# A change to a kernel

A Trainium2 kernel in raw Bass. Each change is traced through the code before it is run; then its result is given, and at the end why.

## The inputs

From the reference program:

~~~python
D_MODEL = 2048
BATCH = 1
SEQ = 256
DEPTH = 2
N_HEADS = 32
HEAD_DIM = 64
SWA_KV_HEADS = 4
SWA_WINDOW = 128
Q_BLOCK = 128
NSA_KV_HEADS = 4
CMP_LEN = 32
CMP_STRIDE = 16
CMP_HIDDEN = 512
SEL_LEN = 64
SEL_TOPK = 16
NSA_WINDOW = 512
D_FF = 5632
CONV_WIDTH = 3
RMS_EPS = 1e-6
MASK_VALUE = -1e30
FORCE_VALUE = 1e30
N_MIXERS = 2
N_SWA_LAYERS = (DEPTH + 1) // 2
N_NSA_LAYERS = DEPTH // 2
SWA_IN = N_HEADS * HEAD_DIM + 2 * SWA_KV_HEADS * HEAD_DIM
NSA_IN = N_HEADS * HEAD_DIM + 6 * NSA_KV_HEADS * HEAD_DIM + 3 * N_HEADS
F32 = jnp.float32
kernel_name = 'hybrid_swa_sink_nsa_convffn'
_drawn_inputs = setup_inputs
def setup_inputs(seed: int = 0) -> dict:
    key = jax.random.key(seed)
    ks = iter(jax.random.split(key, 32))
    def rnd(shape, scale):
        return jax.random.normal(next(ks), shape, jnp.float32) * scale
    HD = N_HEADS * HEAD_DIM
    return {
        'x': rnd((BATCH, SEQ, D_MODEL), 1.0),
        'norm_g': 1.0 + rnd((DEPTH, 4, D_MODEL), 0.02),
        'swa_w_in': rnd((N_SWA_LAYERS, D_MODEL, SWA_IN), D_MODEL ** -0.5),
        'swa_b_in': rnd((N_SWA_LAYERS, SWA_IN), 0.02),
        'swa_sinks': rnd((N_SWA_LAYERS, N_HEADS), 0.5),
        'swa_w_o': rnd((N_SWA_LAYERS, HD, D_MODEL), HD ** -0.5),
        'swa_b_o': rnd((N_SWA_LAYERS, D_MODEL), 0.02),
        'nsa_w_in': rnd((N_NSA_LAYERS, D_MODEL, NSA_IN), D_MODEL ** -0.5),
        'nsa_cmp_pe': rnd((N_NSA_LAYERS, 2, CMP_LEN, HEAD_DIM), 0.1),
        'nsa_cmp_w1': rnd((N_NSA_LAYERS, 2, CMP_LEN * HEAD_DIM, CMP_HIDDEN), (CMP_LEN * HEAD_DIM) ** -0.5),
        'nsa_cmp_b1': rnd((N_NSA_LAYERS, 2, CMP_HIDDEN), 0.02),
        'nsa_cmp_w2': rnd((N_NSA_LAYERS, 2, CMP_HIDDEN, HEAD_DIM), CMP_HIDDEN ** -0.5),
        'nsa_cmp_b2': rnd((N_NSA_LAYERS, 2, HEAD_DIM), 0.02),
        'nsa_w_o': rnd((N_NSA_LAYERS, HD, D_MODEL), HD ** -0.5),
        'ffn_w_gate': rnd((DEPTH, D_MODEL, D_FF), D_MODEL ** -0.5),
        'ffn_w_up': rnd((DEPTH, D_MODEL, D_FF), D_MODEL ** -0.5),
        'ffn_conv_w': rnd((DEPTH, CONV_WIDTH, D_FF), CONV_WIDTH ** -0.5),
        'ffn_conv_b': rnd((DEPTH, D_FF), 0.02),
        'ffn_w_down': rnd((DEPTH, D_FF, D_MODEL), D_FF ** -0.5),
    }
def setup_inputs(seed=0):
    import zlib
    import numpy as np
    out = dict(_drawn_inputs(seed))
    spreads = {}
    factors = {'nsa_cmp_b1': 6.862, 'nsa_cmp_b2': 4.131, 'ffn_conv_b': 3.557}
    for name, (base, spread) in spreads.items():
        noise = np.random.default_rng([zlib.crc32(name.encode()), seed]).standard_normal(out[name].shape)
        drawn = base * np.exp(spread * noise) if base else spread * noise
        out[name] = jnp.asarray(drawn.astype(out[name].dtype))
    for name, factor in factors.items():
        out[name] = (out[name] * factor).astype(out[name].dtype)
    return out
~~~

## The kernel

This version passes the check below. Parts that the changes do not touch are left out, as marked.

~~~python
from contextlib import ExitStack
import numpy as np
import concourse.bass as bass
from concourse import mybir
F32 = mybir.dt.float32
F32R = mybir.dt.float32r
ALU = mybir.AluOpType
ACT = mybir.ActivationFunctionType
P = 128
S = 256
D = 2048
F = 5632
HD = 64
NH = 32
GROUPS = 4
HPG = NH // GROUPS
# ... lines 17 to 19 left out
UT = UNIT // P
# ... lines 21 to 27 left out
WINDOW = 128
CMP_LEN, CMP_STRIDE = 32, 16
# ... lines 30 to 34 left out
TT = S // P
NP = 16
# ... lines 37 to 45 left out
BLOCKS = 16
LAG = 2
FIRST_SLOT = 3
COMPRESSED, COMPRESSED_TURNED = -1, -2
# ... lines 50 to 55 stand in the diff
    longer = min(max(u - DN0, 0), 4) + min(max(u - DN1, 0), 4)
    return CH * u + (CHF - CH) * longer
CHUNKS = first_chunk(UNITS)
MIXED_AT = first_chunk(KS1)
# ... lines 60 to 65 left out
def halves_before(u):
    without = [b for base in (O0, DN0, O1, DN1) for b in range(base, base + 4)]
    without += [b for base in (Q0, Q1) for b in range(base, base + GROUPS)]
# ... lines 69 to 74 left out
def attention_pairs(layer):
    if layer == 0:
        return [(2 * n, 2 * n + 1) for n in range(HPG // 2)]
    return [(0,)] + [(2 * n + 1, 2 * n + 2) for n in range(HPG)]
def pair_steps():
# ... lines 80 to 82 left out
    at = [[[] for _ in range(slots)] for _ in range(GROUPS - 1)] + [[[] for _ in range(LAST_SLOT + 1)]]
# ... lines 84 to 92 left out
def block_steps():
    unit = CH * UT
    at = [unit * g + o for g in range(GROUPS - 1) for o in (8, 16, 24, 32)]
# ... lines 96 to 116 left out
def block_pairs(b):
    first = (2 * HPG // 2 + 1) * (b // 4) + 1 + 2 * (b % 4)
    return (first, first + 1)
# ... lines 120 to 126 left out
def build_program(nc, x, gains, stream, b_in, b_o, sinks, conv, pe, b1, w2, b2k, b2v, w_gates, out):
    with ExitStack() as ctx:
        def sb(name, shape, dt=F32, c=ctx):
            return c.enter_context(nc.sbuf_tensor(name, [P] + shape if isinstance(shape, list) else shape, dt))
        def sem(name):
            return ctx.enter_context(nc.semaphore(name))
        sets = [ctx.enter_context(nc.psum_tensor(f"set{i}", [P, UT, 512], F32)) for i in range(2)]
        ps_scores = [[sets[1][:, 0, :], sets[1][:, 1, :]], [sets[0][:, 2, :], sets[0][:, 3, :]]]
        ps_turned = sets[1][:, 2, :]
        ps_o = sets[1][:, 3, :]
        norm_banks = [sets[0], sets[1], sets[0], sets[1], sets[1]]
        raw = sb("raw", [RING, CW])
        whi = sb("whi", [RING, CW], F32R)
        wlo = sb("wlo", [RING, CW], F32R)
        x_sb = sb("x_sb", [CH, TT, FC])
        with ExitStack() as c:
# ... lines 143 to 148 stand in the diff
        fold = sb("fold", [HD])
        diag = sb("diag", [TT, P])
        rnorm = sb("rnorm", [S])
        g_sb = sb("g_sb", [8, KT])
# ... lines 153 to 188 left out
        with ExitStack() as c:
# ... lines 190 to 202 left out
            with ExitStack() as c2:
                z_sb = sb("z_sb", [UNIT], F32, c2)
            sb("hold_q", [UT * S], F32, c)
            with ExitStack() as c2:
                k_raw = sb("k_raw", [2, 2, S], F32, c2)
                v_raw = sb("v_raw", [2, 2, S], F32, c2)
            with ExitStack() as c2:
                scored = sb("scored", [2, 2, CAUSAL], F32, c2)
# ... lines 211 to 213 left out
            kc_all = sb("kc_all", [GROUPS * 2 * NP], F32, c)
            vc_all = sb("vc_all", [HD], F32, c)
            with ExitStack() as c2:
                repeat = sb("repeat", [GROUPS, HPG, NP], F32, c2)
            with ExitStack() as c2:
# ... lines 219 to 224 stand in the diff
            bias_c = sb("bias_c", [TT, HPG, NP], F32, c)
            with ExitStack() as c2:
                probs = sb("probs", [2, 2, 2, CAUSAL], F32, c2)
            with ExitStack() as c2:
                wg_raw = sb("wg_raw", [KT, 96], F32, c2)
# ... lines 230 to 236 left out
            low_c = sb("low_c", [TT, HPG], F32, c)
            sum_c = sb("sum_c", [TT, HPG], F32, c)
            with ExitStack() as c2:
                cmp_h = sb("cmp_h", [2, UT, GROUPS * NC], F32, c2)
# ... lines 241 to 249 stand in the diff
        raw_in = [sem(f"raw_in{i}") for i in range(RING)]
        hi_ready, lo_ready, chunk_used = sem("hi_ready"), sem("lo_ready"), sem("chunk_used")
        raw_first, hi_first, lo_first = sem("raw_first"), sem("hi_first"), sem("lo_first")
        h_hi_first, h_first = sem("h_hi_first"), sem("h_first")
# ... lines 254 to 272 left out
        total_ready, recip_ready, probs_ready = sem("total_ready"), sem("recip_ready"), sem("probs_ready")
        probs_turned, turned_copied = sem("probs_turned"), sem("turned_copied")
        o_ready, o_hi_ready, o_read = sem("o_ready"), sem("o_hi_ready"), sem("o_read")
# ... lines 276 to 283 left out
        gate_turned, q_first = sem("gate_turned"), sem("q_first")
        cmp_probs = sem("cmp_probs")
        vc_rep_done, vc_done = sem("vc_rep_done"), sem("vc_done")
        cmp_scored, cmp_copied = sem("cmp_scored"), sem("cmp_copied")
# ... lines 288 to 293 stand in the diff
        diag_part = sem("diag_part")
        N_CONST = 9
        def items_before(layer, g=0):
            return (0 if layer == 0 else GROUPS * HPG) + g * len(attention_items(layer))
        def bias_before(layer):
            return 0 if layer == 0 else HPG + 3 * HPG
# ... lines 300 to 305 left out
        def group_pair(layer, m):
            return divmod(m, len(attention_pairs(layer)))
# ... lines 308 to 314 left out
        def items_through(layer, m):
            return item(layer, m, -1) + 1
        def scaled_item(layer, m, h):
            g, n = group_pair(layer, m)
            return item(layer, m, h) if layer == 0 else item(layer, m, h) - (g + 1)
# ... lines 320 to 331 left out
        def set_of(u):
# ... lines 333 to 336 left out
            base = next(b for b in (DN1, FF1, O1, DN0, FF0, O0) if u >= b)
# ... lines 338 to 396 left out
        def _(pool):
# ... lines 398 to 401 left out
            nc.gpsimd.affine_select(out=ident[:], in_=ident[:], compare_op=ALU.not_equal, fill=1.0, base=0,
                                    pattern=[[-1, P]], channel_multiplier=1).then_inc(filled, 1)
            pool.wait_ge(filled, 4)
            nc.gpsimd.tensor_tensor(fold[:], ident[:, 0:HD], ident[:, HD:P], ALU.add).then_inc(filled, 1)
            pool_sem = [0]
            made = sem("made")
            def step(ins):
                pool_sem[0] += 1
                ins.then_inc(made, 1)
                pool.wait_ge(made, pool_sem[0])
            def causal(t, window):
                step(nc.gpsimd.affine_select(out=t[:, 0:P], in_=t[:, 0:P], compare_op=ALU.is_ge, fill=FAR,
                                             base=0, pattern=[[-1, P]], channel_multiplier=1))
                last = nc.gpsimd.affine_select(out=t[:, P:], in_=t[:, P:], compare_op=ALU.is_ge, fill=FAR,
                                               base=P, pattern=[[-1, S]], channel_multiplier=1)
                if window:
                    step(last)
                    last = nc.gpsimd.affine_select(out=t[:, P:], in_=t[:, P:], compare_op=ALU.is_ge, fill=FAR,
                                                   base=WINDOW - 1 - P, pattern=[[1, S]], channel_multiplier=-1)
                return last
            def bias_tables(layer):
# ... lines 423 to 430 left out
                if layer == 1:
                    step(nc.gpsimd.iota(dist[:, 0:2 * NP].rearrange("p (t n) -> p t n", t=TT),
                                        pattern=[[P, TT], [-CMP_STRIDE, NP]], base=1 - CMP_LEN, channel_multiplier=1,
                                        allow_small_or_imprecise_dtypes=True))
                    for i in range(HPG):
                        slope = float(np.exp2(np.float32(-8.0 * (i + 1) / NH)))
                        step(nc.gpsimd.tensor_scalar(bias_c[:, :, i, :], dist[:, 0:2 * NP].rearrange("p (t n) -> p t n", t=TT),
                                                     slope, 1.0, ALU.mult, ALU.mult))
                    nc.gpsimd.affine_select(out=bias_c[:], in_=bias_c[:], compare_op=ALU.is_ge, fill=FAR, base=1 - CMP_LEN,
                                            pattern=[[P, TT], [0, HPG], [-CMP_STRIDE, NP]],
                                            channel_multiplier=1).then_inc(bias_ready, 1)
                    step(nc.gpsimd.memset(kc_all[:], 0.0))
                    step(nc.gpsimd.memset(repeat[:], 0.0))
                    for g in range(GROUPS):
                        step(nc.gpsimd.tensor_copy(repeat[0:GROUPS * NC, g, :, 0:NC],
                                                   ident[0:GROUPS * NC, g * NC:(g + 1) * NC].unsqueeze(1).to_broadcast(
                                                       [GROUPS * NC, HPG, NC])))
# ... lines 448 to 466 stand in the diff
                    nc.gpsimd.memset(blocks[0][:, :, :, GROUPS * NC:HD].bitcast(F32), 0.0).then_inc(pads_ready, 1)
                    nc.gpsimd.memset(blocks[1][:, :, :, GROUPS * NC:HD].bitcast(F32), 0.0).then_inc(pads_ready, 1)
                else:
                    pool.wait_ge(chunk_used, 2)
                bias_tables(layer)
# ... lines 472 to 478 stand in the diff
                    if kind == "cmp":
                        return
                    b, n = block_of(layer, m)
                    pool.wait_ge(recip_ready, items_through(layer, m))
                    pool.sem_inc(passed_pool, 1)
                    ends = (0, P, CAUSAL)
                    for h, s in enumerate(pair_heads(layer, m)):
                        i, kind = attention_items(layer)[s]
                        if kind == "swa":
                            e = probs[:, b % 2, n, h, :]
                            nc.gpsimd.tensor_tensor(e[:, P:S], e[:, P:S], e[:, S:CAUSAL], ALU.add).then_inc(rows_merged, 1)
                            nc.gpsimd.tensor_scalar(e[:, 0:P], e[:, 0:P], recip[:, n, h, 0:1], 1.0, ALU.mult, ALU.mult)
                            pool.wait_ge(rows_merged, 2 * m + h + 1)
                            nc.gpsimd.tensor_scalar(e[:, P:S], e[:, P:S], recip[:, n, h, 1:2], 1.0, ALU.mult,
                                                    ALU.mult).then_inc(probs_ready, 1)
# ... lines 494 to 499 left out
                        ins.then_inc(probs_ready, 1)
                def mask_turned(m):
                    n = m % 2
                    pool.wait_ge(turned_copied, items_through(layer, m))
                    nc.gpsimd.affine_select(out=turned[:, n, :, S:CAUSAL], in_=turned[:, n, :, P:S], compare_op=ALU.is_ge,
                                            fill=0.0, base=0, pattern=[[0, 2], [1, P]],
                                            channel_multiplier=-1).then_inc(turned_masked, 1)
                def next_bias(m):
                    g = group_pair(layer, m)[0]
                    if g == GROUPS - 1:
                        return
                    for h, s in enumerate(pair_heads(layer, m)):
# ... lines 512 to 515 left out
                        pool.sem_inc(passed_pool, 1)
                        t = bias_c[:].rearrange("p a b n -> p (a b n)") if kind == "cmp" else bias[:, i, :]
                        nc.gpsimd.tensor_scalar(t, t, 0.25, 1.0, ALU.mult, ALU.mult).then_inc(bias_ready, 1)
                for m in range(PAIRS[layer]):
                    normalize(m)
# ... lines 521 to 528 stand in the diff
                pool.wait_ge(chunk_used, first_chunk(ff))
                nc.gpsimd.tensor_copy(cw[:].rearrange("p a b -> p (a b)"), conv_sb[:, layer, 0, :]).then_inc(cw_ready, 1)
                with pool.Fori(1, NF) as f:
                    pool.wait_ge(conv_step, f * 3 + layer * 3 * NF)
                    nc.gpsimd.tensor_copy(cw[:].rearrange("p a b -> p (a b)"),
                                          conv_sb[:, layer, f, :]).then_inc(cw_ready, 1)
        @block.tensor
        def _(pe):
            mm = nc.tensor.matmul
            def chunk(c, last_c, g, slot, u, rhs, width, kt0, at, tile_before=None, spread=0, low_ready=0):
                w = width
                for j in range(CK):
# ... lines 541 to 548 left out
                    if first and low_ready:
                        pe.wait_ge(lo_ready, g + 1)
                        for t in range(UT):
                            if t >= CK and set_of(u) == 0:
                                pe.wait_ge(evacuated, UT * (u - 1) + CK * (t - 1))
                            elif at is not None:
                                pe.wait_ge(evacuated, at + t)
# ... lines 556 to 575 left out
                    for t in range(UT + 1):
                        if t < UT:
                            if tile_before and t % CK == 0:
                                tile_before(c * UT + j * CK + t // CK)
                            if c == 0 and j == 0 and at is not None:
                                pe.wait_ge(evacuated, at + t)
# ... lines 582 to 596 left out
            def unit(u, source, lp=None, width=S, waits=None, tile_before=None, after_chunk=None, spread=0, low_ready=0):
# ... lines 598 to 600 left out
                at = None if v is None else more_e + (UT * v + 1)
# ... lines 602 to 609 left out
            def token_chunk(u, k, source, c, g, tile_before=None):
# ... lines 611 to 615 left out
                for m, (j, t, i) in enumerate(turns):
# ... lines 617 to 624 left out
                    part = slice(S * (i == 2) + t * P, S * (i == 2) + (t + 1) * P)
# ... lines 626 to 744 left out
            def attention(layer, host):
                items = attention_items(layer)
                q0 = (Q0, Q1)[layer]
                if layer == 0:
                    at = pair_steps()[host]
# ... lines 750 to 781 left out
                def turn(m, h):
# ... lines 783 to 785 left out
                    if pair_item(layer, m)[1] == "cmp":
                        pe.wait_ge(cmp_probs, group_pair(layer, m)[0] + 1)
                        for t in range(TT):
                            ins = nc.tensor.transpose(ps_turned[:, t * P:(t + 1) * P],
                                                      probs_c[:, t].rearrange("p a n -> p (a n)"), ident[:])
                    else:
                        pe.wait_ge(probs_ready, scaled_item(layer, m, h) + 1)
                        b, n = block_of(layer, m)
                        e = probs[:, b % 2, n, h, :]
                        for t in range(3 if layer == 1 else TT):
                            ins = nc.tensor.transpose(ps_turned[:, t * P:(t + 1) * P], e[:, t * P:(t + 1) * P], ident[:])
                    ins.then_inc(probs_turned, 1)
                def outputs(m, n):
                    i, kind = pair_item(layer, m)
                    g = group_pair(layer, m)[0]
                    p = i // 2
                    pe.wait_ge(turned_copied, items_through(layer, m))
# ... lines 803 to 813 stand in the diff
                    if kind == "swa":
                        pe.wait_ge(o_read, m // 2 * 2)
                    o = ps_o[:, 0:S] if layer == 1 else ps_o[:, m % 2 * S:(m % 2 + 1) * S]
                    v = v_nat[:, 1 if kind == "win" else 0, :, g * HD:(g + 1) * HD]
                    for h in range(2):
                        mm(o[h * HD:(h + 1) * HD, 0:S], v[:, 0, :], turned[:, n, h, 0:S], start=starts, stop=False)
                    for h in range(2):
                        ins = mm(o[h * HD:(h + 1) * HD, P:S], v[:, 1, :], turned[:, n, h, S:CAUSAL], start=False,
                                 stop=kind == "swa")
# ... lines 823 to 834 stand in the diff
                            scores(m, 0)
                        if h == 0 and m % 2 == 0 and m >= LAG + 2:
                            outputs(m - LAG - 2, 0)
                            outputs(m - LAG - 1, 1)
                        if LAG <= m < PAIRS[layer] + LAG:
                            turn(m - LAG, h)
                def blocks_before(tile):
                    for b, k in scoring[tile]:
# ... lines 843 to 846 left out
                        if b < BLOCKS and k in (0, 2):
                            pairs = block_pairs(b)
                            last_group = group_pair(layer, pairs[0])[0] == GROUPS - 1
# ... lines 850 to 899 left out
            def compressed_keys_and_values():
# ... lines 901 to 914 left out
                mm(o, ones[0:1, 0:GROUPS * NC], b2v_sb[0:1, :], start=False, stop=True).then_inc(vc_done, 1)
            def repeat_values():
                pe.wait_ge(vc_ready, 1)
                pe.wait_ge(cmp_made, 1)
# ... lines 919 to 1015 left out
        def _(act):
            A = nc.scalar.activation
            def split(g0, more=0, turn=0):
# ... lines 1019 to 1022 left out
                A(whi[:, slot, :], raw[:, slot, :], ACT.Copy).then_inc(hi_ready, 1)
            def loop_terms(lp):
                return (lp[0] * lp[1], lp[0] * (lp[1] // RING * 16), lp[0] * lp[2]) if lp else (0, 0, 0)
            def unit_first_half(u, lp=None, bias_of=None, scale=1.0, width=S, by_tile=False):
# ... lines 1027 to 1029 left out
                if bias_of is None:
                    if scale == 1.0 and not by_tile:
                        A(half[:, st, :, 0:width], sets[st][:, :, 0:width], ACT.Copy).then_inc(half_ready, UT)
                    else:
                        for t in range(UT):
                            A(half[:, st, t, :], sets[st][:, t, 0:S], ACT.Copy, scale=scale).then_inc(half_ready, 1)
# ... lines 1036 to 1053 left out
            def take_root(k):
                act.wait_ge(total_sq, k + 1)
                A(root[:], sq_total[:], ACT.Sqrt, bias=eps[:], scale=1.0 / D).then_inc(root_ready, 1)
# ... lines 1057 to 1090 left out
            def bias_kv(which):
                act.wait_ge(summed, which + 1)
                t = (k_raw, v_raw)[which]
                for f in range(2):
                    b = 16 + 2 * which + f
                    A(t[:, 0, f, :], t[:, 0, f, :], ACT.Identity, bias=b_in_sb[:, b:b + 1]).then_inc(kv_biased, 1)
            def split_first():
                for j in range(CK):
                    act.wait_ge((raw_first, raw_in[0])[j], 16)
                    A(whi[:, 0, j * UNIT:(j + 1) * UNIT], raw[:, 0, j * UNIT:(j + 1) * UNIT],
                      ACT.Copy).then_inc((hi_first, hi_ready)[j], 1)
# ... lines 1102 to 1136 left out
            def y_evac(u, n, k):
                biased = O0 <= u < O0 + 4
                def evac():
                    for t in range(TT):
# ... lines 1141 to 1150 left out
                        A(dst, src, ACT.Square, accum_out=sq_y[:, t, k:k + 1]).then_inc(y_squared, 1)
                        if k == 3:
                            act.wait_ge(y_squared, 8 * n + 7 + t)
                            act.wait_ge(y_part_ready, n + 1)
                            A(root[:, t:t + 1], sq_y[:, t, 3:4], ACT.Sqrt, bias=y_part[:, t:t + 1],
                              scale=1.0 / D).then_inc(y_root, 1)
                return evac
            def attention(layer, host):
                if layer == 0:
                    at = pair_steps()[host]
                else:
                    scoring, raising, turning = [steps[host] for steps in block_steps()]
                def copy_turned(m, h):
# ... lines 1164 to 1171 stand in the diff
                    if layer == 1 and b > 0:
                        act.wait_ge(o_ready, items_through(layer, block_pairs(b - 1)[1]))
                    if layer == 0 and m >= 2:
                        act.wait_ge(o_ready, items_through(layer, m - 2))
                    wide = S if layer == 0 else CAUSAL
                    A(turned[:, n, h, 0:wide], ps_turned[:, 0:wide], ACT.Copy).then_inc(turned_copied, 1)
# ... lines 1178 to 1183 stand in the diff
                    i, kind = attention_items(layer)[attention_pairs(layer)[n][h]]
                    if kind == "cmp":
                        act.wait_ge(cmp_step, g * 6 + 3)
                        A(probs_c[:], probs_c[:], ACT.Exp, scale=-1.0).then_inc(exp_ready, 1)
# ... lines 1188 to 1191 left out
                    for t in range(TT):
                        cols = slice(ends[t], ends[t + 1])
                        ins = A(probs[:, pair_block % 2, b, h, cols], scored[:, b, h, cols], ACT.Exp, bias=neg_max[:, b, h, t:t + 1],
                                scale=-1.0, accum_out=sums[:, b, h, t:t + 1])
                    if kind == "swa":
                        ins = A(sink_e[:, b, h, :], neg_max[:, b, h, :], ACT.Exp,
                                bias=sinks_sb[:, g * HPG + i:g * HPG + i + 1])
                    ins.then_inc(exp_ready, 1)
                def pair_high(m):
                    g = group_pair(layer, m)[0]
                    p = pair_item(layer, m)[0] // 2
                    act.wait_ge(o_ready, items_through(layer, m))
                    A(os_[:, g * 4 + p, 0:S], ps_o[:, 0:S], ACT.Copy).then_inc(o_hi_ready, 1)
                def twin_high(m):
                    act.wait_ge(o_ready, items_through(layer, m + 1))
                    A(os_[:, m:m + 2, 0:S], ps_o[:].rearrange("p (a s) -> p a s", a=2), ACT.Copy).then_inc(o_hi_ready, 2)
# ... lines 1208 to 1250 left out
            for layer in range(2):
# ... lines 1252 to 1254 left out
                else:
                    prenorm(2, 4, KC1)
                    def kc_evac():
                        act.dma_start(wg_raw[:], w_gates).then_inc(late_in, 16)
                        act.dma_start(w2k_sb[:, :, 0:HD], w2[:, 0]).then_inc(late_in, 16)
                        act.dma_start(w2k_sb[:, :, HD:P], w2[:, 0]).then_inc(late_in, 16)
# ... lines 1261 to 1263 left out
                def block_high(n):
                    act.wait_ge(block_built, n + 1)
                    A(blocks[n][:, :, 0, 0:GROUPS * NC], block_f[:], ACT.Copy).then_inc(block_hi, 1)
                def gate_weights_high():
                    act.wait_ge(late_in, 64)
                    A(wg_split[:, :, 0, :], wg_raw[:], ACT.Copy).then_inc(wg_hi, 1)
                def copy_z(n):
# ... lines 1271 to 1275 left out
                    A(z_sb[:], sets[1][:, 3 * n, :], ACT.Copy).then_inc(z_ready, 1)
                def copy_gates():
                    act.wait_ge(gate_dot, 1)
                    A(gate_t[0:96, :], sets[1][0:96, 1, 0:S], ACT.Copy).then_inc(gate_half, 1)
# ... lines 1280 to 1287 left out
                def copy_values():
                    for w in range(2):
                        act.wait_ge(v_turned, 2 + w)
                        A(v_nat[:, w].rearrange("p a b -> p (a b)"), sets[1][:, 1 - w, :], ACT.Copy).then_inc(v_ready, 1)
                def after_values():
                    if layer == 0:
                        act.wait_ge(v_turned, 1)
                        A(v_nat[:, 0].rearrange("p a b -> p (a b)"), sets[1][:, 0, :], ACT.Copy).then_inc(v_ready, 1)
# ... lines 1296 to 1300 left out
                    act.wait_ge(cmp_made, 1)
# ... lines 1302 to 1308 left out
                    A(vc_all[0:GROUPS * NC, :], ps_o[0:GROUPS * NC, 0:HD], ACT.Copy).then_inc(vc_ready, 1)
# ... lines 1310 to 1317 left out
                def copy_repeated():
                    act.wait_ge(vc_rep_done, 1)
                    A(vc_rep[:, 0, :], sets[1][:, 0, 0:GROUPS * HD], ACT.Copy).then_inc(vc_rep_hi, 1)
# ... lines 1321 to 1366 left out
                def ffn_pair(ff, lp, f, first=False):
# ... lines 1368 to 1373 left out
                    A(gate[:], gate[:], ACT.Silu).then_inc(gate_ready, 1)
# ... lines 1375 to 1379 left out
                    A(hid[:, bass.ds(f * UT, UT), 0:S], gate[:], ACT.Copy).then_inc(hid_hi, 1)
# ... lines 1381 to 1388 left out
            for c in range(CH):
                act.wait_ge(x_turned, CH * 4 + c + 1)
                for part in [slice(0, CK)] if c < CH - 1 else [slice(0, 1), slice(1, 2)]:
                    A(out_f[:, c * CK + part.start:c * CK + part.stop, :],
                      norm_banks[4][:, c % UT, part.start * S:part.stop * S].rearrange("p (a s) -> p a s", s=S),
                      ACT.Copy).then_inc(out_ready, 1)
        @block.vector
        def _(dve):
# ... lines 1397 to 1427 left out
            def token_sum(squares, squared, value):
                dve.wait_ge(squared, value)
                V.tensor_reduce(sq_total[:], squares[:], mybir.AxisListType.X, ALU.add).then_inc(total_sq, 1)
# ... lines 1431 to 1437 left out
            def part_of_y(n):
                V.tensor_reduce(y_part[:], sq_y[:, :, 0:3], mybir.AxisListType.X, ALU.add).then_inc(y_part_sum, 1)
                dve.wait_ge(y_part_sum, n + 1)
                V.tensor_scalar(y_part[:], y_part[:], 1.0 / D, EPS, ALU.mult, ALU.add).then_inc(y_part_ready, 1)
# ... lines 1442 to 1503 left out
            def after_q0_split(c):
# ... lines 1505 to 1510 left out
                if c == RING + 3:
                    dve.wait_ge(const_in, 16 * N_CONST)
                    V.tensor_scalar(b_q[:], b_in_sb[:, 0:16], -HD ** -0.5, None, ALU.mult).then_inc(prepared, 1)
                    V.tensor_scalar(neg_sinks[:], sinks_sb[:], -1.0, None, ALU.mult).then_inc(prepared, 1)
# ... lines 1515 to 1522 left out
            def scale_y(u, n, k, t):
                cols = slice(k * UNIT, (k + 1) * UNIT)
                gain = gain_rows[:, cols].rearrange("p (a f) -> p a f", a=CK)
                part = y[:, CK * k:CK * (k + 1), t, :]
                dve.wait_ge(y_squared, 8 * n + 2 * k + t + 1)
                if O0 <= u < O0 + 4:
                    V.tensor_tensor(part, part, gain, ALU.mult).then_inc(y_scaled, 1)
                    return
                V.tensor_tensor(part, sets[0][:, CK * (k % 2) + t, :].rearrange("p (a f) -> p a f", a=CK), gain,
                                ALU.mult).then_inc(evacuated, CK)
            def y_evac(u, n, k):
                def evac():
# ... lines 1535 to 1538 left out
                    if O0 <= u < O0 + 4:
                        bias_row = bo_rows[:, k * UNIT:(k + 1) * UNIT].rearrange("p (a f) -> p a f", a=CK)
                        for t in range(TT):
                            dve.wait_ge(y_first if t == 0 else chunk_used, 4 * n + k + 1 if t == 0 else end_of(u))
                            V.tensor_tensor(y[:, CK * k:CK * (k + 1), t, :],
                                            sets[0][:, CK * (k % 2) + t, :].rearrange("p (a f) -> p a f", a=CK), bias_row,
                                            ALU.add).then_inc(evacuated, CK)
# ... lines 1546 to 1555 left out
            def norms(n, u_last, gain, u=None):
# ... lines 1557 to 1566 left out
                if u is None:
                    for t in range(TT):
                        inverse_of_y(n, t)
                        V.tensor_scalar(diag[:, t, :], ident[:], r_token[:, t:t + 1], None, ALU.mult).then_inc(diag_part, 1)
# ... lines 1571 to 1579 left out
                for t in range(TT):
                    inverse_of_y(n, t)
                    V.scalar_tensor_tensor(x_sb[:, 0, t, 0:P], y[:, 0, t, 0:P], r_token[:, t:t + 1], x_sb[:, 0, t, 0:P],
                                           ALU.mult, ALU.add).then_inc(x_half, 1)
# ... lines 1584 to 1611 left out
            def times_r(u, t, k):
                dve.wait_ge(evacuated, UT * (u + 1))
                V.tensor_tensor(t, t, row_of_r(t.shape[1]), ALU.mult).then_inc(summed, 1)
                dve.wait_ge(summed, k)
            def attention(layer, host):
                if layer == 0:
                    at = pair_steps()[host]
                else:
                    scoring = block_steps()[0][host]
                def add_bias(m, h):
# ... lines 1622 to 1626 left out
                    if kind == "cmp":
# ... lines 1628 to 1630 left out
                        V.tensor_tensor(flat, ps_scores[0][0][:, 0:TT * HPG * NP], bias_c[:].rearrange("p a b n -> p (a b n)"),
                                        ALU.add).then_inc(scores_read, 1)
# ... lines 1633 to 1649 left out
                def reciprocals(m):
                    g = group_pair(layer, m)[0]
                    i, kind = pair_item(layer, m)
                    dve.wait_ge(exp_ready, items_through(layer, m))
                    if kind == "cmp":
                        V.tensor_reduce(sum_c[:], probs_c[:], mybir.AxisListType.X, ALU.add).then_inc(cmp_step, 1)
# ... lines 1656 to 1659 left out
                        dve.wait_ge(recip_ready, items_through(layer, m))
                        gates_c = gates[:].rearrange("p t (h k) -> p t h k", k=3)[:, :, g * HPG:(g + 1) * HPG, 0]
                        V.tensor_tensor(sum_c[:], sum_c[:], gates_c, ALU.mult).then_inc(cmp_step, 1)
                        dve.wait_ge(cmp_step, g * 6 + 6)
                        V.tensor_tensor(probs_c[:], probs_c[:], sum_c[:].unsqueeze(3).to_broadcast([P, TT, HPG, NP]),
                                        ALU.mult).then_inc(cmp_probs, 1)
                        return
                    pair_block, b = block_of(layer, m)
                    if layer == 1 and pair_block > 0:
                        dve.wait_ge(probs_ready, scaled_item(layer, block_pairs(pair_block - 1)[b], -1) + 1)
                    if layer == 0 and m >= 2:
                        dve.wait_ge(probs_ready, scaled_item(layer, m - 2, -1) + 1)
                    tot = sums
                    if kind == "swa":
                        V.tensor_tensor(total[:, b], sums[:, b], sink_e[:, b], ALU.add).then_inc(total_ready, 2)
                        tot = total
                        dve.wait_ge(total_ready, g * HPG + (i + 2))
                    V.reciprocal(recip[:, b].rearrange("p a b -> p (a b)"),
# ... lines 1678 to 1684 stand in the diff
                    p = pair_item(layer, m)[0] // 2
                    dve.wait_ge(o_hi_ready, 16 * layer + 4 * g + (p + 1))
                    at_pair = os_[:, g * 4 + p, :]
                    V.tensor_tensor(at_pair[:, S:2 * S], ps_o[:, 0:S], at_pair[:, 0:S].bitcast(F32),
                                    ALU.subtract).then_inc(o_read, 1)
                def twin_low(m):
                    dve.wait_ge(o_hi_ready, m + 2)
                    V.tensor_tensor(os_[:, m:m + 2, S:2 * S], ps_o[:].rearrange("p (a s) -> p a s", a=2),
                                    os_[:, m:m + 2, 0:S].bitcast(F32), ALU.subtract).then_inc(o_read, 2)
                def pairs_step(tile):
                    for m, h in at[tile]:
# ... lines 1696 to 1758 left out
            for layer in range(2):
# ... lines 1760 to 1777 left out
                def read_kv(n):
                    dve.wait_ge(chunk_used, used_up((KS1, KW1)[n]))
                    for k, t in enumerate((k_raw, v_raw)):
                        V.tensor_tensor(t[:, n], sets[0][:, 2 * n + k, :].rearrange("p (f s) -> p f s", f=2), row_of_r(2),
                                        ALU.mult).then_inc(evacuated, 2)
                    dve.wait_ge(evacuated, UT * ((KS1, KW1)[n] + 1))
                    dve.sem_inc(summed, 1)
                def sum_gates():
                    dve.wait_ge(gate_half, 1)
                    V.tensor_tensor(gate_t[0:96, :], gate_t[0:96, :], sets[1][0:96, 1, S:2 * S], ALU.add).then_inc(gate_summed, 1)
                    dve.wait_ge(gate_summed, 1)
                    V.tensor_tensor(gate_t[0:96, :], gate_t[0:96, :], rnorm[0:96, :], ALU.mult).then_inc(gate_scaled, 1)
                def invert_gates():
                    dve.wait_ge(gate_exp, 1)
                    V.tensor_scalar(gates[:], gates[:], 1.0, None, ALU.add).then_inc(gate_plus, 1)
# ... lines 1793 to 1798 left out
                def q_evac(u):
                    g = u - q0
                    for half_unit in range(2):
# ... lines 1802 to 1809 left out
                        V.scalar_tensor_tensor(qg[:, 2 * half_unit:2 * half_unit + 2, :],
                                               bank.rearrange("p (t s) -> p t s", t=2), -HD ** -0.5, row_of_r(2),
                                               ALU.mult, ALU.mult).then_inc(evacuated if layer == 1 else q_scaled, 2)
# ... lines 1813 to 1850 left out
                def ffn_pair(ff, lp, f, first=False):
# ... lines 1852 to 1862 left out
                    V.tensor_tensor(gate_in[:, :, 2:], gate_in[:, :, 2:], row_of_r(UT), ALU.mult).then_inc(ffn_scaled, 1)
# ... lines 1864 to 1884 left out
                    V.tensor_tensor(up[:, :, 2:], up[:, :, 2:], row_of_r(UT), ALU.mult).then_inc(ffn_scaled, 1)
                    dve.wait_ge(ffn_scaled, scaled + 2)
                    dve.wait_ge(gate_ready, f + (NF * layer + 1))
                    V.tensor_tensor(gate[:], gate[:], up[:, :, 2:], ALU.mult).then_inc(hid_f, 1)
# ... lines 1889 to 1909 left out
    for layer in range(2):
# ... lines 1911 to 1945 left out
~~~

## The check

Each version is built for the chip and then run in the instruction-level simulator with its race detector on. The run must end, and the outputs must be finite and agree with the reference within bounds. A version can fail by a data race, a semaphore race, a deadlock, NaN or inf, wrong values, a read of memory that it has not written, or a refusal by the build. The simulator fills memory that was never written with NaN and refuses most reads of bytes that still belong to an earlier tile.

## Change 1, to the kernel above

~~~diff
--- before.py
+++ after.py
@@ -50,6 +50,9 @@
 LAST_SLOT = 47
 PAIR_ORDER = [(0, c) for c in range(5)] + [(1, 0), (0, 5)] + [(1, c) for c in range(1, 6)] + [(0, 6), (0, 7), (1, 6), (1, 7)]
 IDLE_PRODUCTS = (4, 3)
+PAIR_ROWS = 2 * NP
+STACK_ROWS = 3 * PAIR_ROWS
+STACK_AFTER = {3: (0,), 5: (1,), 7: (2, 3)}
 FIRST_PRODUCTS = 10
 OUT_PARTS = [(0, 4, 2), (4, 8, 4), (8, 12, 6), (12, 14, 7), (14, 15, 8), (15, 16, 9)]
 def first_chunk(u):
@@ -143,6 +146,7 @@
             half = sb("half", [2, UT, S], F32, c)
         with ExitStack() as c:
             turned = sb("turned", [2, 2, CAUSAL], F32, c)
+            vc_g = sb("vc_g", [GROUPS, 2, HD], F32R, c)
         sb("hold_half", [2 * UT * S])
         ones = sb("ones", [P])
         ident = sb("ident", [P])
@@ -219,6 +223,7 @@
                 vc_rep = sb("vc_rep", [2, GROUPS * HD], F32R, c2)
             sb("hold_r", [GROUPS * HPG * NP], F32, c)
             own_head = sb("own_head", [HPG], F32, c)
+            own_pair = sb("own_pair", [2], F32, c)
             gates = sb("gates", [TT, 96], F32, c)
             dist = sb("dist", [CAUSAL], F32, c)
             bias = sb("bias", [HPG, CAUSAL], F32, c)
@@ -241,9 +246,8 @@
                 w2k_sb = sb("w2k_sb", [UT, P], F32, c2)
                 w2v_sb = sb("w2v_sb", [UT, HD], F32, c2)
             with ExitStack() as c2:
-                vc_g = sb("vc_g", [2, UT, 2, HD], F32R, c2)
+                stack_c = sb("stack_c", [UT, S], F32R, c2)
                 probs_c = sb("probs_c", [TT, HPG, NP], F32, c2)
-                turned_f = sb("turned_f", [S], F32, c2)
                 turned_c = sb("turned_c", [2, S], F32R, c2)
                 scored_c = sb("scored_c", [S], F32, c2)
         rows = nc.dram_tensor("rows", [5, D], F32, kind="Internal").ap()
@@ -288,6 +292,7 @@
         vc_rep_hi, turned_low = sem("vc_rep_hi"), sem("turned_low")
         v_parted, rows_merged, turned_masked = sem("v_parted"), sem("rows_merged"), sem("turned_masked")
         cmp_made, vc_rep_ready, v_staged, cmp_step = sem("cmp_made"), sem("vc_rep_ready"), sem("v_staged"), sem("cmp_step")
+        stacked = sem("stacked")
         summed, ffn_scaled = sem("summed"), sem("ffn_scaled")
         passed_dve, passed_pool = sem("passed_dve"), sem("passed_pool")
         out_ready, out_done = sem("out_ready"), sem("out_done")
@@ -448,19 +453,30 @@
                     step(nc.gpsimd.memset(own_head[:], 1.0))
                     step(nc.gpsimd.affine_select(out=own_head[:], in_=own_head[:], compare_op=ALU.is_ge, fill=0.0, base=0,
                                                  pattern=[[-NP, HPG]], channel_multiplier=1))
-                    nc.gpsimd.affine_select(out=own_head[:], in_=own_head[:], compare_op=ALU.is_ge, fill=0.0,
-                                            base=NP - 1, pattern=[[NP, HPG]], channel_multiplier=-1).then_inc(cmp_made, 1)
+                    step(nc.gpsimd.affine_select(out=own_head[:], in_=own_head[:], compare_op=ALU.is_ge, fill=0.0,
+                                                 base=NP - 1, pattern=[[NP, HPG]], channel_multiplier=-1))
+                    step(nc.gpsimd.tensor_tensor(own_pair[:], own_head[:, 0:2], own_head[:, 2:4], ALU.add))
+                    nc.gpsimd.tensor_tensor(own_pair[:], own_pair[:], own_head[:, 4:6], ALU.add).then_inc(cmp_made, 1)
                     pool.wait_ge(cmp_made, 1)
-            def mask_values(g):
+            def mask_values():
+                for part, at in ((0, slice(0, 2 * PAIR_ROWS)), (1, slice(2 * PAIR_ROWS, STACK_ROWS))):
+                    for g in range(GROUPS):
+                        rows_of = 2 * PAIR_ROWS if part == 0 else PAIR_ROWS
+                        ins = nc.gpsimd.tensor_tensor(
+                            vc_g[at, g],
+                            vc_rep[at, part, g * HD:(g + 1) * HD].bitcast(F32).unsqueeze(1).to_broadcast([rows_of, 2, HD]),
+                            own_pair[at].unsqueeze(2).to_broadcast([rows_of, 2, HD]), ALU.mult)
+                        ins.then_inc(v_staged, 1)
+                        pool.wait_ge(v_staged, GROUPS * part + g + 1)
+            def stack_pair(g, p):
+                pool.wait_ge(turned_low, g + 1)
                 if g > 0:
-                    last_win = g * len(attention_pairs(1)) - 1
-                    pool.wait_ge(o_ready, items_through(1, last_win))
-                for part in range(2):
-                    ins = nc.gpsimd.tensor_tensor(
-                        vc_g[:, part].rearrange("p a b d -> p (a b) d"),
-                        vc_rep[:, part, g * HD:(g + 1) * HD].bitcast(F32).unsqueeze(1).to_broadcast([P, HPG, HD]),
-                        own_head[:].unsqueeze(2).to_broadcast([P, HPG, HD]), ALU.mult)
-                ins.then_inc(v_staged, 1)
+                    pool.wait_ge(o_ready, items_through(1, block_pairs(4 * (g - 1) + p)[1]))
+                own = slice(p * PAIR_ROWS, (p + 1) * PAIR_ROWS)
+                for k, part in enumerate((0, 1, 0)):
+                    nc.gpsimd.tensor_copy(stack_c[k * PAIR_ROWS:(k + 1) * PAIR_ROWS, p, :],
+                                          turned_c[own, part, :]).then_inc(stacked, 1)
+                    pool.wait_ge(stacked, 3 * (UT * g + p) + k + 1)
             for layer in range(2):
                 if layer == 1:
                     pool.wait_ge(chunk_used, first_chunk(KC1))
@@ -472,7 +488,7 @@
                 if layer == 1:
                     pool.wait_ge(gates_ready, 1)
                     pool.wait_ge(vc_rep_ready, 1)
-                    mask_values(0)
+                    mask_values()
                 def normalize(m):
                     i, kind = pair_item(layer, m)
                     g = group_pair(layer, m)[0]
@@ -521,8 +537,12 @@
                     next_bias(m)
                     if layer == 0 and m > 0:
                         mask_turned(m - 1)
-                    if layer == 1 and m > HPG and group_pair(layer, m)[1] == 2:
-                        mask_values(group_pair(layer, m)[0])
+                    if layer == 1:
+                        g, r = group_pair(layer, m)
+                        if r in STACK_AFTER:
+                            pool.wait_ge(probs_ready, scaled_item(layer, m, -1) + 1)
+                        for p in STACK_AFTER.get(r, ()):
+                            stack_pair(g, p)
                 if layer == 0:
                     mask_turned(PAIRS[0] - 1)
                 ff = FF0 if layer == 0 else FF1
@@ -803,11 +823,6 @@
                     if layer == 0:
                         pe.wait_ge(v_parted, 1)
                         pe.wait_ge(turned_masked, m + 1)
-                    def compressed(start):
-                        mm(ps_o[:, 0:S], vc_g[:, 0, p].rearrange("p b d -> p (b d)"), turned_c[:, 0, :], start=start, stop=False)
-                        mm(ps_o[:, 0:S], vc_g[:, 0, p].rearrange("p b d -> p (b d)"), turned_c[:, 1, :], start=False, stop=False)
-                        return mm(ps_o[:, 0:S], vc_g[:, 1, p].rearrange("p b d -> p (b d)"), turned_c[:, 0, :], start=False,
-                                  stop=False)
                     starts = kind in ("swa", "sel")
                     if kind == "sel":
                         pe.wait_ge(o_read, 16 * layer + 4 * g + p)
@@ -823,12 +838,11 @@
                         if h == 0 or kind != "win" or p == 0:
                             ins.then_inc(o_ready, 1)
                     if kind == "win":
-                        pe.wait_ge(v_staged, g + 1)
-                        pe.wait_ge(turned_low, g + 1)
-                        values = [vc_g[:, part, p].rearrange("p b d -> p (b d)") for part in range(2)]
-                        mm(ps_o[:, 0:S], values[0], turned_c[:, 0, :], start=False, stop=False)
-                        mm(ps_o[:, 0:S], values[0], turned_c[:, 1, :], start=False, stop=False)
-                        mm(ps_o[:, 0:S], values[1], turned_c[:, 0, :], start=False, stop=True).then_inc(o_ready, 1)
+                        if g == 0 and p == 0:
+                            pe.wait_ge(v_staged, 2 * GROUPS)
+                        pe.wait_ge(stacked, 3 * (UT * g + p + 1))
+                        mm(ps_o[:, 0:S], vc_g[0:STACK_ROWS, g].rearrange("p b d -> p (b d)"), stack_c[0:STACK_ROWS, p, :],
+                           start=False, stop=True).then_inc(o_ready, 1)
                 def pairs_before(tile):
                     for m, h in at[tile]:
                         if h == 0 and m < PAIRS[layer]:
@@ -1164,8 +1178,8 @@
                     act.wait_ge(probs_turned, item(layer, m, h) + 1)
                     if pair_item(layer, m)[1] == "cmp":
                         if m > 0:
-                            act.wait_ge(o_ready, items_through(layer, m - 1))
-                        A(turned_f[:], ps_turned[:, 0:S], ACT.Copy)
+                            act.wait_ge(stacked, 3 * UT * group_pair(layer, m)[0])
+                        A(scored_c[:], ps_turned[:, 0:S], ACT.Copy)
                         A(turned_c[:, 0, :], ps_turned[:, 0:S], ACT.Copy).then_inc(turned_copied, 1)
                         return
                     b, n = block_of(layer, m)
@@ -1178,6 +1192,8 @@
                 def copy_scores(m):
                     g = group_pair(layer, m)[0]
                     act.wait_ge(cmp_scored, g + 1)
+                    if g > 0:
+                        act.wait_ge(turned_low, g)
                     A(scored_c[:], ps_scores[0][1][:, 0:S], ACT.Copy).then_inc(cmp_copied, 1)
                 def exponents(m, h):
                     g, n = group_pair(layer, m)
@@ -1678,7 +1694,7 @@
                                  tot[:, b].rearrange("p a b -> p (a b)")).then_inc(recip_ready, 2)
                 def turned_c_low(m):
                     dve.wait_ge(turned_copied, items_through(layer, m))
-                    V.tensor_tensor(turned_c[:, 1, :], turned_f[:], turned_c[:, 0, :].bitcast(F32),
+                    V.tensor_tensor(turned_c[:, 1, :], scored_c[:], turned_c[:, 0, :].bitcast(F32),
                                     ALU.subtract).then_inc(turned_low, 1)
                 def pair_low(m):
                     g = group_pair(layer, m)[0]
~~~

### Trace

1. Hunks in order.
- Constants: `PAIR_ROWS` = 2·16 = 32, `STACK_ROWS` = 96, `STACK_AFTER = {3: (0,), 5: (1,), 7: (2, 3)}`.
- `vc_g` moves into the scope of `turned`, shape [128, 4, 2, 64] F32R, 2048 bytes a partition.
- New `own_pair` [128, 2] F32.
- The old `vc_g` and `turned_f` go; new `stack_c` [128, UT, 256] F32R.
- New semaphore `stacked`.
- Pool: `own_pair` built from `own_head`; `mask_values()` writes all four groups once; new `stack_pair(g, p)`.
- Pool: `mask_values()` is called once; the m loop calls `stack_pair` by `STACK_AFTER`.
- PE: the unused `compressed` is removed; three matmuls become one over rows 0:96, waiting on `v_staged` and `stacked`.
- ACT `copy_turned`: the `o_ready` wait becomes a `stacked` wait; `scored_c` replaces `turned_f`.
- ACT `copy_scores`: new wait on `turned_low`.
- DVE `turned_c_low` reads `scored_c`.

2. Values. `sets[1][:, 3, :]` gives UT ≥ 4, and [P, 4, 512] fp32 twice is 16 KiB, so UT = 4. `own_head[q, i]` is 1 for 16i ≤ q ≤ 16i+15. `own_pair` column 0 sums heads 0, 2, 4 (rows 0-15, 32-47, 64-79) and column 1 sums heads 1, 3, 5. So in each 32-row block, rows 0-15 select b = 0 and rows 16-31 select b = 1. `vc_g` rows 0:64 come from the high part and rows 64:96 from the low part. The stack order `(0, 1, 0)` yields hi·hi + hi·lo + lo·hi, the three old products. Rows 32p:32p+32 of `turned_c` are heads 2p and 2p+1 with n inside. The old mask took head i from rows 16i+n of `vc_rep`, and `repeat` is broadcast over HPG, so the rows repeat with period 16. The arithmetic agrees.

3. `own_pair` ordering. The last `affine_select` and the first add are now inside `step`, which waits on `made`. The final add increments `cmp_made` and `pool.wait_ge(cmp_made, 1)` follows. Closed by those waits.

4. Does `vc_g` fit the region it shares? Its scope closes before `hold_half` reserves 2·4·256·4 = 8192 bytes. `turned` takes 2·2·CAUSAL·4. From `pattern=[[-1, S]]` over `t[:, P:]`, CAUSAL = 384, so 6144 bytes. Then 6144 + 2048 = 8192: it fits exactly, without reaching `ones`. `vc_g` covers bytes 6144 to 8191 of that region. In `half` [2, 4, 256] these are `half[:, 1, 2:4, :]`, since slot 1 starts at 4096 and each t is 1024 bytes. The c2 scope shrinks: 4096 bytes of `vc_g` become 4096 of `stack_c`, and 1024 of `turned_f` go.

5. Does `half` conflict with `vc_g`? `vc_g` is now written once, after `pool.wait_ge(gates_ready, 1)` and `pool.wait_ge(vc_rep_ready, 1)`, and must survive until the last group's matmul. `unit_first_half` writes `half[:, st, :, 0:width]`. `turned` lives in the same region, overlapping slot 0 and `half[:, 1, 0:2]`, but it is rewritten for every pair, while `vc_g` is not. The calls of `unit_first_half` and the readers of `half` are left out, so the printed lines show neither a write during layer-1 attention nor an unordered earlier read. This stays open as a risk.

6. `mask_values` legality and counts. Operands start at partition 0 with 64 rows and at partition 64 with 32 rows, the same for both inputs and the output, all SBUF. An F32R output from F32 inputs on Pool was the old form too, and rows 96-127 are neither written nor read: the matmul takes `0:STACK_ROWS`. `v_staged` runs 1..4 then 5..8, each followed by a wait; PE waits for `2 * GROUPS` = 8, the total.

7. Pair numbering. Layer 1 has 9 pairs a group: r = 0 is the compressed item, and `block_pairs(b)` = 9·(b//4) + 1 + 2·(b%4). Head pair p therefore uses r = 2p+1 (sel) and r = 2p+2 (win). Stacks are issued at r = 3 (p 0), 5 (p 1), 7 (p 2 and 3). `stacked` after stack (g, p) is 3·(4g+p+1): 3, 6, 9, 12 for g = 0, and 48 at g = 3, p = 3. The PE wait `3 * (UT * g + p + 1)` matches. The inner wait `3 * (UT * g + p) + k + 1` gives 1, 2, 3 first and 46, 47, 48 last.

8. `stack_pair` copies. Source rows 32p:32p+32 go to rows 0:32, 32:64, 64:96, so Pool copies between 32-aligned blocks with different starts. The Trainium skill, GPSIMD Engine Reference, states that each core works on its own 16 partitions for ordinary compute; whether the builder accepts a shifted `tensor_copy` it does not say. No printed line decides this; it is a possible refusal. Read after write: `pool.wait_ge(turned_low, g + 1)` follows the DVE subtract, which waited on `turned_copied`. Write after read of `stack_c[:, p]`: for g = 1, p = 0 the wait is `o_ready` through pair 2, whose last increment is on the stacked matmul itself. For p = 0 the left-out condition `p == 0` adds one more increment at h = 1, covering the compressed item, and that arrangement is unchanged.

9. Deadlock between Pool and PE? Stack (g, 0) is issued after `normalize` of r = 3 and needs `turned_low` ≥ g+1. That needs PE `turn` of r = 0, ACT's copy and DVE's subtract. PE's `outputs` of r = 2 needs the stack. A cycle exists if PE issues `outputs(r = 2)` ahead of work that `normalize(r = 3)` needs, such as scores of r = 3. For p = 1, `outputs(r = 4)` against scores of r = 5; for p = 2, `outputs(r = 6)` against scores of r = 7. Scores of block b+1 against outputs of block b are placed by `block_steps` and `blocks_before`, which are left out. The printed `act.wait_ge(o_ready, ... block_pairs(b - 1)[1])` sits in `copy_turned`, after probabilities, and DVE's `reciprocals` waits only on `probs_ready` of the previous block. `probs` is double-buffered by `b % 2`, which fits scoring one block ahead. No cycle is shown.

10. `turned_c` overwrite. For g = 1 ACT waits `stacked` ≥ 12, reached at pair 7 of group 0, after every Pool read of group 0's `turned_c`. PE no longer reads `turned_c`, so the dropped `o_ready` wait guarded nothing else; DVE's read of part 0 precedes `turned_low` ≥ g, which those stacks waited on.

11. `scored_c` reuse. `copy_scores` writes it, PE reads it in `turn_scores`, then `copy_turned` overwrites it after `probs_turned`, which follows `cmp_probs` and so the exponent chain. The next group's `copy_scores` waits `turned_low` ≥ g, closing DVE's read. That wait would block ACT for good if `copy_scores` of group g preceded `copy_turned` of group g−1, nine pairs earlier; their order is placed by `block_steps`, which is left out. The first copy carries no increment; the second ACT copy increments `turned_copied`, the pairing inherited from `turned_f`.

12. Weighing. No printed line gives a certain fault. Open in order of being met: a refusal of the shifted Pool copy (step 8), a race or overwrite of `vc_g` through `half` (step 5), a cycle (step 9). The riskiest new access closed on the page is the rewrite of `stack_c[:, p]`, closed by `pool.wait_ge(o_ready, items_through(1, block_pairs(4 * (g - 1) + p)[1]))`. The forecast is a pass, with moderate confidence.

Verdict before the run: it passes the check (chance of passing: 57 in 100).

### Result

The version passed the check. It also gave the right result on a Trainium2 chip.

## Why change 1 passed

A near version failed with a data race:

~~~text
RaceCondition: Serialization hazard (Pool instruction with Q7 core 2 reading SBUF partitions 32-47 then Pool instruction with Q7 core 0 reading SBUF partitions 32-47): the earlier instruction is Pool instruction #276 and engine Pool is only synchronized with Pool instructions through #266 when the current instruction issues; two Q7 cores both reading, or both writing, the same 16 SBUF partitions at the same time can corrupt data and hang the Pool engine (seen on trn2 hardware). Make the Pool engine wait for the earlier instruction's completion before it issues the current one.
Earlier instruction:
[cut]
~~~

From that version to this one:

~~~diff
--- before.py
+++ after.py
@@ -540,4 +540,6 @@
                     if layer == 1:
                         g, r = group_pair(layer, m)
+                        if r in STACK_AFTER:
+                            pool.wait_ge(probs_ready, scaled_item(layer, m, -1) + 1)
                         for p in STACK_AFTER.get(r, ()):
                             stack_pair(g, p)
~~~

The weak point is the Pool copy in `stack_pair` from `turned_c[own, part, :]` into `stack_c`, whose source and destination partitions differ except where k equals p. The Trainium skill, GPSIMD Engine Reference, states that consecutive Pool instructions are no barrier between cores. The message adds the deciding rule: two Q7 cores must not both read, or both write, the same 16 partitions at once. On trn2 this has been seen to corrupt data and hang the engine, as the message says; the near version was not run on a chip.

For p = 1 and k = 0, rows 32:64 go to rows 0:32. That fits core 0 reading partitions 32-47. The text of the earlier reader on core 2 (#276) is cut; it is likely a scaling in `normalize`, since the added wait covers Pool instructions only up to the last scaling of pair m, and a `next_bias` instruction of that same pair would be issued after it.

The near version lacks `pool.wait_ge(probs_ready, scaled_item(layer, m, -1) + 1)`. `normalize` ends on `then_inc(probs_ready, 1)` with no Pool wait after it, and the `turned_low` and `o_ready` waits in `stack_pair` concern DVE and PE. The added wait makes Pool see pair m's scaling complete before the first shifted copy, and `pool.wait_ge(stacked, 3 * (UT * g + p) + k + 1)` separates the copies from each other and from later Pool work. The kernel before the change has no `stack_pair`.

The trace in hindsight. The pass was forecast without finding the closing line: step 8 treated the shifted Pool copy as a possible refusal and never tested it against earlier Pool instructions, and no step mentions the new Pool wait on `probs_ready`, which step 1's list of the hunks leaves out. Step 12 named the rewrite of `stack_c`, closed by the `o_ready` wait, as the riskiest access closed on the page, while the near version failed on the Q7 hazard. Two details are refuted by printed lines, without bearing on the verdict: step 8 calls the condition `p == 0` left out, though the diff prints `if h == 0 or kind != "win" or p == 0:`, and step 9 says `reciprocals` waits only on `probs_ready`, though it first has `dve.wait_ge(exp_ready, items_through(layer, m))`. Steps 5, 9 and 11 rested on left-out lines. The result settles three doubts: the build accepts the shifted copy, `half` does not race with or spoil `vc_g` in this run, and no Pool and PE cycle forms. Step 8's ground for its doubt, taken as a fixed set of 16 partitions for each core, is false: in a Pool compute instruction the cores are counted from the operand's start partition.

To carry over. When a change adds a Pool instruction that reads, or writes, 16 partitions which another Pool instruction also reads, or also writes, from an operand with a different start partition, check that Pool waits for the completion of the earlier of the two before it issues the later one, whether or not source and destination of the new instruction start at the same partition.
